# A change to a kernel

A Trainium2 kernel in raw Bass. Each change is traced through the code before it is run; then its result is given, and at the end why.

## The inputs

From the reference program:

~~~python
D_MODEL = 1024
BATCH = 1
SEQ = 512
DEPTH = 1
GLA_HEADS = 4
GLA_DK = 128
GLA_DV = 256
GLA_GATE_RANK = 16
GLA_TAU = 16.0
GLA_CHUNK = 64
NSA_HEADS = 8
NSA_GROUPS = 2
NSA_REP = NSA_HEADS // NSA_GROUPS
NSA_DH = 64
NSA_CMP_LEN = 32
NSA_CMP_STRIDE = 16
NSA_SLC_LEN = 64
NSA_N_SEL = 16
NSA_WINDOW = 512
NSA_Q_BLOCK = 128
D_FF = 2816
RMS_EPS = 1e-6
NEG = -1e30
GLA_QK_W = GLA_HEADS * GLA_DK
GLA_V_W = GLA_HEADS * GLA_DV
NSA_Q_W = NSA_HEADS * NSA_DH
NSA_KV_W = NSA_GROUPS * NSA_DH
NSA_GATE_W = NSA_HEADS * 3
IN_SPLITS = (GLA_QK_W, GLA_QK_W, GLA_V_W, GLA_V_W, GLA_GATE_RANK,
             NSA_Q_W, NSA_KV_W, NSA_KV_W, NSA_KV_W, NSA_KV_W, NSA_KV_W, NSA_KV_W,
             NSA_GATE_W, D_MODEL, D_MODEL)
IN_WIDTH = 4 * GLA_QK_W // 2 + 2 * GLA_V_W + GLA_GATE_RANK + NSA_Q_W + 6 * NSA_KV_W + NSA_GATE_W + 2 * D_MODEL
GRID_W = 64
D_MIX = D_MODEL
D_CONV = D_MIX // 2
D_ATTN = D_MIX - D_CONV
HEAD_DIM = 64
N_HEADS = D_ATTN // HEAD_DIM
CONV_WIDTH = 31
def setup_inputs(seed=0):
    out = dict(first_inputs(seed))
    for name, value in second_inputs(seed + 1).items():
        if name != "x":
            out[name + "_2"] = value
    return out
def setup_inputs(seed=0):
    import zlib
    import numpy as np
    out = dict(_drawn_inputs(seed))
    spreads = {}
    factors = {'nsa_cmp_pe_k': 8.0,
     'norm1_g_2': 8.0,
     'q_norm_g_2': 8.0,
     'k_norm_g_2': 8.0,
     'rpb_2': 8.0,
     'dw_bias_2': 20.001,
     'conv_ln_g_2': 29.197,
     'conv_ln_b_2': 31.276,
     'norm2_g_2': 5.865}
    for name, (base, spread) in spreads.items():
        noise = np.random.default_rng([zlib.crc32(name.encode()), seed]).standard_normal(out[name].shape)
        drawn = base * np.exp(spread * noise) if base else spread * noise
        out[name] = jnp.asarray(drawn.astype(out[name].dtype))
    for name, factor in factors.items():
        out[name] = (out[name] * factor).astype(out[name].dtype)
    return out
~~~

## The kernel

This version passes the check below. Parts that the changes do not touch are left out, as marked.

~~~python
from contextlib import ExitStack
import numpy as np
import concourse.bass as bass
from concourse import mybir
ALU = mybir.AluOpType
ACT = mybir.ActivationFunctionType
F32 = mybir.dt.float32
F32R = mybir.dt.float32r
I32 = mybir.dt.int32
AX = mybir.AxisListType
P = 128
S = 512
TT = S // P
D = 1024
KD = D // P
FF = 2816
KF = FF // P
EPS = 1e-6
NEG = -1e30
GH, DK, DV, RANK, TAU, CH = 4, 128, 256, 16, 16.0, 64
NCH = S // CH
NH, NG, DH = 8, 2, 64
NR = NH // NG
CL, CST = 32, 16
NCMP = (S - CL) // CST + 1
NCP = 32
GATE_ROW = 32
GW, GR, NAC = 64, 8, 16
NACH = 16
QC = 16
KC = 32
TAPS = 31
HP = TAPS // 2
# ... lines 34 to 41 stand in the diff
CB = 8
CW = CB * P
NBANK = 4
class Phase:
    def __init__(self, name, nt, k, c0, t0, b0):
        self.name, self.nt, self.k, self.c0, self.t0, self.b0 = name, nt, k, c0, t0, b0
# ... lines 48 to 51 left out
        self.nc4 = len(self.starts4)
# ... lines 53 to 58 left out
    def last_chunk(self, tile):
        return self.chunk_of(tile, self.k - 1)[0] + 1
# ... lines 61 to 67 left out
PH, NCHUNK, NTILE, NBLOCK = plan()
# ... lines 69 to 116 left out
def two_blocks_kernel(nc, A):
    with ExitStack() as ctx:
        def sb(name, shape, dt=F32, scope=ctx):
            return scope.enter_context(nc.sbuf_tensor(name, shape, dt))
        sems = {}
        def sem(name):
            if name not in sems:
                sems[name] = ctx.enter_context(nc.semaphore(name))
            return sems[name]
        xT = sb("xT", [P, KD, S])
# ... lines 127 to 129 left out
        aH = sb("aH", [P, KD, S], F32R)
        aL = sb("aL", [P, KD, S], F32R)
# ... lines 132 to 136 left out
        nr = sb("nr", [P, S])
# ... lines 138 to 140 left out
        pj = sb("pj", [P, 35, S], F32, sc1)
        kcT = sb("kcT", [P, NCP], F32, sc1)
        vcS = sb("vcS", [NG * NCP, P], F32, sc1)
# ... lines 144 to 146 left out
        hid = sb("hid", [P, 2, NCMP], F32, sc1)
        w2k = sb("w2k", [P, DH], F32, sc1)
        w2v = sb("w2v", [P, DH], F32, sc1)
        wa2 = sb("wa2", [RANK, GH * DK], F32, sc1)
# ... lines 151 to 155 left out
        xs = pj[:, 27:35, :].rearrange("p a s -> p (a s)").rearrange("p (t d) -> p t d", t=TT)
        with ExitStack() as gla:
            bT = sb("bT", [P, GH, S], F32, gla)
# ... lines 159 to 163 left out
            attnT = sb("attnT", [P, TT, P], F32, gla)
# ... lines 165 to 187 left out
        with ExitStack() as ffn:
            fH = sb("fH", [P, KF, S], F32R, ffn)
            fL = sb("fL", [P, KF, S], F32R, ffn)
            z2T = sb("z2T", [P, KD, S], F32, ffn)
        with ExitStack() as sc2:
# ... lines 193 to 196 left out
            bt = sb("bt", [P, NH, GR, BM], F32, sc2)
# ... lines 198 to 201 left out
            s2, p2 = sp2[:, 0:3], sp2[:, 3:6]
            vst = sp2[:, 0:TT]
            pT2 = sb("pT2", [P, 2, GR * KC], F32, sc2)
            nm2 = sb("nm2", [P, 16], F32, sc2)
            rs2 = sb("rs2", [P, 16], F32, sc2)
            spread = sb("spread", [NACH, NACH * DH], F32, sc2)
            o2 = nt_[:].rearrange("p (i d) -> p i d", i=TT)
        with ExitStack() as last:
            os_ = sb("os_", [P, TT, D], F32, last)
        B = [ctx.enter_context(nc.psum_tensor(f"bank{i}", [P, S], F32)) for i in range(8)]
        def cst(name):
            at, w = CT_AT[name]
            return ct[:, at:at + w]
        def vec(name, i=0):
            return pv[:, PV_AT[name] + i:PV_AT[name] + i + 1]
        ident, ones = cst("ident"), cst("ones")
        biasg = [cst("bias0"), cst("bias1")]
        biasc = cst("biasc").rearrange("p (i g n) -> p i g n", g=NG, n=NCP)
        maskc = cst("maskc").rearrange("p (i g n) -> p i g n", g=NG, n=NCP)
        maskn = cst("maskn").rearrange("p (i c) -> p i c", c=KC)
        GROUPS = [(g, br, i) for g in range(NG) for br in range(2) for i in range(TT)]
        NST = len(GROUPS)
        NSQ = NST + 1
        STEPS2 = [(pp, hf, i) for pp in range(2) for hf in range(2) for i in range(TT)]
        NS2 = len(STEPS2)
# ... lines 227 to 232 stand in the diff
        MBANK = (1, 7)
# ... lines 234 to 240 stand in the diff
                sp.dma_start(raw[:, c_slot, :], A["w"][:, bass.ds(block0 * P, CW)])\
                    .then_inc(sem(f"w_landed{c_slot}"), 16)
            for p in PH.values():
                n4 = p.nt // 4
                if p.c0 == 0:
                    for j in range(4):
                        load(j % 2, j - 1 if j >= 2 else None, p.starts4[j])
                with sp.Fori(1 if p.c0 == 0 else 0, n4) as it:
                    for j in range(p.nc4):
                        load((p.c0 + j) % 2, it * p.nc4 + (p.c0 + j - 1), it * p.blocks4 + (p.b0 + p.starts4[j]))
# ... lines 251 to 260 stand in the diff
                pool.wait_ge(sem("w_hi"), n)
                pool.tensor_tensor(wL[:, c_slot, :], raw[:, c_slot, :], wH[:, c_slot, :].bitcast(F32),
                                   ALU.subtract).then_inc(sem("w_lo"), 1)
            def lows(c0, c1):
                with pool.Fori(0, (c1 - c0) // 2) as it:
                    for j in range(2):
                        low((c0 + j) % 2, it * 2 + (c0 + j + 1))
                if (c1 - c0) % 2:
                    low((c1 - 1) % 2, c1)
            def add_residual(name):
                for kt in range(KD):
                    pool.wait_ge(sem(name + "_mul"), kt + 1)
                    pool.tensor_tensor(xT[:, kt, :], xT[:, kt, :], tmp[:, kt % 2, :], ALU.add).then_inc(sem(name), 1)
# ... lines 274 to 298 left out
            pool.wait_ge(sem("gla_fin"), 2 * GH)
# ... lines 300 to 305 left out
            pool.memset(bt[:], 0.0).then_inc(sem("bt_zero"), 1)
# ... lines 307 to 321 left out
            pool.wait_ge(sem("bt_landed"), 16 * QC)
# ... lines 323 to 332 left out
        def _(act):
            act.dma_start(ct[:], A["ct"]).then_inc(sem("ct_landed"), 16)
            act.dma_start(pv[:], A["pv"]).then_inc(sem("pv_landed"), 16)
            act.dma_start(wa2[:], A["wa2"]).then_inc(sem("small_landed"), 16)
# ... lines 337 to 340 left out
            for name, dst in (("w2k", w2k), ("w2v", w2v)):
                for g in range(NG):
                    act.dma_start(dst[g * DH:(g + 1) * DH], A[name]).then_inc(sem("small_landed"), 16)
            act.preload_act_table_set("natural_log_exp_and_others")
            def high(c_slot, landed, used):
                act.wait_ge(sem(f"w_landed{c_slot}"), landed)
                if used is not None:
                    act.wait_ge(sem("chunk_done"), used)
                act.activation(wH[:, c_slot, :], raw[:, c_slot, :], ACT.Copy).then_inc(sem("w_hi"), 1)
            def ahead(p, j, it=0, last=False):
                if last and p.c0 + p.nc4 * (p.nt // 4 - 1) + j + 2 >= NCHUNK:
                    act.wait_ge(sem("chunk_done"), it * p.nc4 + (p.c0 + j + 1))
                    return
                s = (p.c0 + j) % 2
                n = (p.c0 + j) // 2 + 2
                act.wait_ge(sem(f"w_landed{s}"), it * (p.nc4 * 8) + 16 * n)
                act.wait_ge(sem("chunk_done"), it * p.nc4 + (p.c0 + j + 1))
                act.activation(wH[:, s, :], raw[:, s, :], ACT.Copy).then_inc(sem("w_hi"), 1)
            def ahead_beside(p, j, it, per):
                s = (p.c0 + j) % 2
                act.wait_ge(sem(f"w_landed{s}"), it * (per * 8) + 16 * ((p.c0 + j) // 2 + 2))
                act.wait_ge(sem("chunk_done"), it * per + (p.c0 + j + 1))
                act.activation(wH[:, s, :], raw[:, s, :], ACT.Copy).then_inc(sem("w_hi"), 1)
            def gemm(p, evict=None, mid=None):
                def body(it, tiles, base, last=False, mid=None):
                    q = 0
                    for t in range(tiles):
                        while q < p.last_chunk(t):
                            ahead(p, base * p.nc4 // 4 + q, it, last)
                            q += 1
                        if mid is not None and t == 1:
                            mid()
                        if evict is not None:
                            evict(it, base + t)
                n4 = p.nt // 4
                if mid is not None:
                    body(0, 4, 0, mid=mid)
                    with act.Fori(1, n4) as it:
                        body(it, 4, 0)
                elif p.name == PHASES[-1][0]:
                    with act.Fori(0, n4 - 1) as it:
                        body(it, 4, 0)
                    body(n4 - 1, 4, 0, True)
                else:
                    with act.Fori(0, n4) as it:
                        body(it, 4, 0)
                if p.nt % 4:
                    body(0, p.nt % 4, n4 * 4)
# ... lines 389 to 394 left out
            def rsqrt(n, rows=P, r=nr):
                act.wait_ge(sem("nx_ready"), n)
                act.activation(r[0:rows, :], nx[0:rows, :], ACT.Ln).then_inc(sem("ln_ready"), 1)
                act.wait_ge(sem("ln_ready"), n)
                act.activation(r[0:rows, :], r[0:rows, :], ACT.Exp, scale=-0.5).then_inc(sem("nr_ready"), 1)
            def high_of_x(use, gain, ready=None, norm=None):
                for kt in range(KD):
                    if ready is not None:
                        act.wait_ge(sem(ready), kt + 1)
                    act.activation(aH[:, kt, :], xT[:, kt, :], ACT.Copy, scale=vec(gain, kt))\
                        .then_inc(sem(use + "_hi"), 1)
                for kt in range(KD if norm is not None else 0):
                    square(norm * KD + kt, lambda: xT[:, kt, :])
            high(0, 16, None)
# ... lines 409 to 432 stand in the diff
                act.wait_ge(sem("gla_head"), h + 1)
                act.activation(qe[:], bh, ACT.Exp, scale=1 / TAU).then_inc(sem("gla_exp"), 1)
                act.activation(ke[:], bh, ACT.Exp, scale=-1 / TAU).then_inc(sem("gla_exp"), 1)
                act.activation(dec[:], bT[:, bass.ds(h, 1), CH - 1::CH], ACT.Exp, scale=1 / TAU)\
                    .then_inc(sem("gla_exp"), 1)
                act.activation(tmp[:], pj[:, bass.ds(h * 2 + GV, 2), :], ACT.Copy).then_inc(sem("gla_v"), 1)
# ... lines 439 to 452 left out
            act.wait_ge(sem("gla_head"), GH + 1)
            act.activation(pj[:, GRR:GRR + KD, :], pj[:, GRR:GRR + KD, :], ACT.Silu).then_inc(sem("r_silu"), 1)
            act.preload_act_table_set("natural_log_exp_and_others")
            act.activation(rs4, bT[:], ACT.Ln).then_inc(sem("gla_rs"), 1)
            act.wait_ge(sem("gla_rs"), 1)
            act.activation(rs4, rs4, ACT.Exp, scale=-0.5).then_inc(sem("gla_rs"), 1)
            with act.Fori(0, NR) as r:
# ... lines 460 to 476 left out
                act.activation(pj[:, bass.ds(r + NQ, 1), :], B[4][:].unsqueeze(1), ACT.Copy).then_inc(sem("nsa_out"), 1)
            act.wait_ge(sem("gla_fin"), 2 * GH)
            for kt in range(KD):
                act.activation(aH[:, kt, :], pj[:, GRR + kt, :], ACT.Copy).then_inc(sem("og_hi"), 1)
            def gate(dst, tiles):
                act.wait_ge(sem("bank_free"), NBANK + PH["mgn"].t0 + tiles)
                act.activation(dst, dst, ACT.Sigmoid).then_inc(sem("gates_mix"), 1)
            gate(sg, KD)
            def gate_and_split():
                gate(sgn, 2 * KD)
                for kt in range(KD // 2):
                    act.activation(onH[:, kt, :], pj[:, NQ + kt, :], ACT.Copy).then_inc(sem("on_hi"), 1)
            gemm(PH["pg"], mid=gate_and_split)
            def high_mix(it, t):
                act.wait_ge(sem("bank_free"), it * 4 + (NBANK + PH["pn"].t0 + t + 1))
# ... lines 492 to 494 left out
            def square_of(p, u, src):
                def after(it, t):
                    square(u * KD + t, lambda: src[:, bass.ds(it * 4 + t, 1), :].rearrange("p o s -> p (o s)"), it,
                           (sem("bank_free"), it * 4 + (NBANK + p.t0 + t + 1)))
# ... lines 499 to 528 left out
            rsqrt(4)
            high_of_x("h3", "g_norm1", "res2", 4)
            p = PH["in2"]
            for t in range(8):
                ahead(p, t)
                if t == 1:
                    rsqrt(5)
# ... lines 536 to 546 stand in the diff
                .then_inc(sem("conv_mul"), 1)
            def taps(it, t, n):
                for u in range(t, t + n):
                    act.wait_ge(sem("conv_add"), it * 6 + u)
                    act.sem_inc(sem("act_held"), 1)
                    act.activation(tmp[:, u % 2, :], up[:, 3, bass.ds(it * 6 + u, S)], ACT.Copy,
                                   scale=pv[:, bass.ds(it * 6 + (w + u), 1)]).then_inc(sem("conv_mul"), 1)
            with act.Fori(0, 4) as it:
                for j in range(2):
                    ahead_beside(p, 8 + j, it, 2)
                    taps(it, 1 + 3 * j, 3)
                    act.wait_ge(sem("bank_free"), it * 2 + (NBANK + p.t0 + 9 + j))
# ... lines 559 to 562 left out
            def spread_values(j):
                act.wait_ge(sem("bank_free"), NBANK + p.t0 + 17 + j)
                if j:
                    act.wait_ge(sem("na_VT"), j)
                for i in range(TT):
                    act.activation(vst[:, i, :].rearrange("p (r c) -> p r c", r=GR),
                                   pk[:, 16 + j, :].rearrange("p (r c) -> p r c", r=GR)[:, :, KEY_BASE[i]:KEY_BASE[i] + KC],
                                   ACT.Copy).then_inc(sem("na_vst"), 1)
            def values(j):
                act.wait_ge(sem("na_VT"), j + 1)
                for b in range(2):
                    act.activation(VS[:, 2 * b:2 * b + 2, :, j * P:(j + 1) * P],
# ... lines 575 to 580 stand in the diff
            taps(0, 29, 2)
            values(0)
            spread_values(1)
            ahead(p, 18)
            values(1)
            act.preload_act_table_set("natural_log_exp_and_others")
            rsqrt(6, NACH, ssum)
# ... lines 588 to 593 left out
            with act.Fori(0, 2) as it:
                def queries_keys(pp):
                    act.activation(q2[:, pp, :].rearrange("p (i r c) -> p i r c", i=TT, r=GR),
                                   pk[:, bass.ds(it * 2 + (pp + 8), 1), :].rearrange("p o (r i c) -> p (o i) r c", r=GR, i=TT),
                                   ACT.Copy, scale=DH ** -0.5).then_inc(sem("na_qk"), 1)
# ... lines 599 to 629 left out
            for j in range(4):
                act.wait_ge(sem("conv_silu"), j + 1)
                act.activation(aH[:, j, :], yT[:, j, :], ACT.Copy).then_inc(sem("conv_hi"), 1)
            n4 = 6 * KD + 4
            gemm(PH["out2c"], lambda it, t: square(n4 + t, lambda: xT[:, bass.ds(it * 4 + t, 1), :].rearrange("p o s -> p (o s)"), it,
                                                   (sem("bank_free"), it * 4 + (NBANK + PH["out2c"].t0 + t + 1))))
# ... lines 636 to 646 stand in the diff
                for t in range(tiles):
                    if mid is not None and t == 2:
                        mid()
                    pe.wait_ge(sem("bank_free"), it * 4 + (p.t0 + base + t + 1))
                    bank = B[(p.t0 + base + t) % NBANK]
                    for k in range(p.k):
                        q, b = p.chunk_of(t, k)
                        q += base * p.nc4 // 4
                        s = (p.c0 + q) % 2
                        if b == 0:
                            pe.wait_ge(sem("w_lo"), it * p.nc4 + (p.c0 + q + 1))
                        if first is not None and t == 0:
                            pe.wait_ge(sem(first), k + 1)
                        hi, lo = wH[:, s, b * P:(b + 1) * P], wL[:, s, b * P:(b + 1) * P]
                        pe.matmul(bank[:], hi, H[:, k, :], start=(k == 0), stop=False)
                        pe.matmul(bank[:], hi, L[:, k, :], start=False, stop=False)
                        mm = pe.matmul(bank[:], lo, H[:, k, :], start=False, stop=(k == p.k - 1))
                        if b == CB - 1 or k == p.k - 1 and p.k != CB // 2:
                            mm.then_inc(sem("chunk_done"), 1)
            def gemm(p, H=aH, L=aL, first=None, mid=None):
                n4 = p.nt // 4
                if first is not None:
                    tile_products(p, 0, 0, 4, H, L, first, mid)
                with pe.Fori(0 if first is None else 1, n4) as it:
                    tile_products(p, it, 0, 4, H, L)
                if p.nt % 4:
                    tile_products(p, 0, n4 * 4, p.nt % 4, H, L)
            def beside(p, it, per, banks, units, ago):
                for u in units:
# ... lines 676 to 678 left out
                    if k == 0:
                        pe.wait_ge(sem("bank_free"), it * per + (NBANK + p.t0 + t - ago))
                        pe.wait_ge(sem("w_lo"), it * per + (p.c0 + t + 1))
                    hi, lo = wH[:, s, k * P:(k + 1) * P], wL[:, s, k * P:(k + 1) * P]
                    pe.matmul(bank[:], hi, aH[:, k, :], start=(k == 0), stop=False)
                    pe.matmul(bank[:], hi, aL[:, k, :], start=False, stop=False)
                    mm = pe.matmul(bank[:], lo, aH[:, k, :], start=False, stop=(k == KD - 1))
                    if k == KD - 1:
                        mm.then_inc(sem("chunk_done"), 1)
            def total(used, bank):
# ... lines 689 to 708 stand in the diff
                for l in range(CL):
                    for g in range(NG):
                        r = slice(g * DH, (g + 1) * DH)
# ... lines 712 to 728 stand in the diff
                pe.wait_ge(sem("gla_head"), h + 1)
                pe.wait_ge(sem("gla_v"), h + 1)
                for t in range(TT):
                    for e in range(2):
                        mm = pe.transpose(B[t // 2][:, (t % 2) * DV + e * P:(t % 2) * DV + (e + 1) * P],
                                          tmp[:, e, t * P:(t + 1) * P], ident)
                mm.then_inc(sem("gla_vT"), 1)
                at = [0]
                def gate_products():
                    n = R_UNITS[at[0]]
                    first = sum(R_UNITS[:at[0]])
# ... lines 740 to 775 left out
            pe.wait_ge(sem("gla_head"), GH + 1)
            kT = (pj[:, KST, :], pj[:, KWT, :])
            vv = (vsS, vwS)
            with pe.Fori(0, NR) as r:
# ... lines 780 to 792 left out
                for k in range(NSQ + 2):
                    if k < NST:
                        g, br, i = GROUPS[k]
                        row = slice(g * DH, (g + 1) * DH)
                        if k < NG:
                            pe.wait_ge(sem("cmp_read"), r * NG + k + 1)
# ... lines 799 to 840 left out
            pe.wait_ge(sem("bank_free"), NBANK + PH["pg"].t0)
# ... lines 842 to 881 left out
            pe.wait_ge(sem("spread_landed"), 16)
# ... lines 883 to 887 left out
            pe.wait_ge(sem("bank_free"), NBANK + PH["out2n"].t0)
# ... lines 889 to 933 left out
                pe.wait_ge(sem("ln_add"), 3)
                pe.matmul(B[4][:], ones, ssum[:], start=True, stop=True).then_inc(sem("sum_ready"), 1)
            tile_products(p, 0, 0, 4, aH[:, KD // 2:], aL[:, KD // 2:], None, total_channels)
            tile_products(p, 0, 4, 4, aH[:, KD // 2:], aL[:, KD // 2:], None, lambda: total(6 * KD + 4, B[5]))
# ... lines 938 to 951 stand in the diff
            def link(ins):
                chain[0] += 1
                ins.then_inc(sem("dve_link"), 1)
                dve.wait_ge(sem("dve_link"), chain[0])
            dve.memset(nr[:, 0:1], 0.0).then_inc(sem("bank_free"), NBANK)
# ... lines 957 to 969 left out
            def add_square(n, it=0):
                dve.wait_ge(sem("sq_ready"), it * 4 + (n + 1))
                dve.wait_ge(sem("sq_used"), it * 4 + n)
                dve.tensor_tensor(ssum[:], ssum[:], sq[:, n % 2, :], ALU.add).then_inc(sem("sq_used"), 1)
            def norm(sums, n, bank):
                dve.wait_ge(sem("sum_ready"), sums)
                dve.tensor_scalar(nx[:], bank[:], 1.0 / D, EPS, ALU.mult, ALU.add).then_inc(sem("nx_ready"), 1)
# ... lines 977 to 986 left out
            def evict(p, write, groups=None):
                def body(it, base, tiles):
                    for t in range(tiles):
                        dve.wait_ge(sem("chunk_done"), it * p.nc4 + (p.c0 + base * p.nc4 // 4 + p.last_chunk(t)))
                        write(it, base + t, B[(p.t0 + base + t) % NBANK])
                n4 = p.nt // 4 if groups is None else groups
                with dve.Fori(0, n4) as it:
                    body(it, 0, 4)
                if groups is None and p.nt % 4:
                    body(0, n4 * 4, p.nt % 4)
            def normed_to(dst):
                def write(it, t, bank):
                    dve.tensor_tensor(dst[:, bass.ds(it * 4 + t, 1), :], bank[:].unsqueeze(1), nr[:].unsqueeze(1), ALU.mult)\
                        .then_inc(sem("bank_free"), 1)
                return write
            def copy_and_square(dst, u):
                def write(it, t, bank):
                    dve.tensor_scalar(dst[:, bass.ds(it * 4 + t, 1), :], bank[:], 1.0, None, ALU.mult).then_inc(sem("bank_free"), 1)
                    add_square(u * KD + t, it)
                return write
# ... lines 1007 to 1013 stand in the diff
            clear_sum(0)
# ... lines 1015 to 1045 stand in the diff
                dve.wait_ge(sem("chunk_done"), it * per + (p.c0 + t + 1))
                dve.tensor_tensor(pj[:, bass.ds(it * per + (first + t), 1), :], bank[:].unsqueeze(1), nr[:].unsqueeze(1), ALU.mult)\
                    .then_inc(sem("bank_free"), 1)
            def gate_tile(h, t):
                beside(PH["r"], h, 2, t, B[3], GRR)
            with dve.Fori(0, GH) as h:
                bh = bT[:, bass.ds(h, 1), :].rearrange("p o (n c) -> p (o n) c", c=CH)
# ... lines 1053 to 1058 left out
                dve.tensor_tensor(ke[:], pj[:, bass.ds(h + GK, 1), :], ke[:], ALU.mult).then_inc(sem("gla_qk"), 1)
                dve.wait_ge(sem("gla_exp"), h * 4 + 4)
                dve.tensor_tensor(kd[:], pj[:, bass.ds(h + GK, 1), :], kd[:], ALU.mult).then_inc(sem("gla_qk"), 1)
# ... lines 1062 to 1078 left out
                dve.tensor_scalar(pj[:, bass.ds(h + GK, 1), :], B[1][:].unsqueeze(1), vec("gla_g", 1), None, ALU.mult).then_inc(sem("gla_raw"), 1)
# ... lines 1080 to 1083 left out
            dve.wait_ge(sem("gla_head"), GH + 1)
            dve.wait_ge(sem("gates_ready"), 1)
            gview = gates[:].rearrange("p i (g r b) -> p r b i g", g=NG, r=NR)
            with dve.Fori(0, NR) as r:
                for g in range(NG):
                    dve.wait_ge(sem("cmp_s"), r * NG + g + 1)
                    dve.tensor_tensor(scS[:, :, g, :], B[2 + g][:, 0:TT * NCP].rearrange("p (i n) -> p i n", n=NCP),
                                      biasc[:, :, g, :], ALU.add).then_inc(sem("cmp_read"), 1)
                for k in range(NSQ + 1):
# ... lines 1093 to 1102 left out
                    if k == 0:
                        dve.wait_ge(sem("cmp_read"), r * NG + NG)
# ... lines 1105 to 1108 left out
                    if k == 2:
                        dve.wait_ge(sem("cmp_exp"), r + 1)
                        dve.tensor_reduce(rsum[:, 2], scS[:], AX.X, ALU.add).then_inc(sem("cmp_dve"), 1)
# ... lines 1112 to 1145 left out
                dve.tensor_tensor(oav, oav, otv, ALU.add).then_inc(sem("nsa_dve"), 1)
# ... lines 1147 to 1150 left out
                dve.tensor_tensor(oav, oav, otv, ALU.add).then_inc(sem("nsa_acc"), 1)
                dve.wait_ge(sem("gla_fin"), 2 * GH)
# ... lines 1153 to 1155 left out
            def times_gate(it, t, bank):
                s_ = sg[:, bass.ds(it * 4 + t, 1), :]
                dve.tensor_tensor(s_, bank[:], s_, ALU.mult).then_inc(sem("bank_free"), 1)
# ... lines 1159 to 1164 left out
            def add_gated(it, t, bank):
                dve.wait_ge(sem("bank_free"), it * 4 + (NBANK + PH["pn"].t0 + t - 1))
# ... lines 1167 to 1170 left out
                dve.tensor_tensor(s_, s_, tmp[:, t % 2, :].unsqueeze(1), ALU.add).then_inc(sem("bank_free"), 1)
# ... lines 1172 to 1174 left out
            dve.wait_ge(sem("bank_free"), NBANK + PH["pn"].t0)
# ... lines 1176 to 1197 left out
                        dve.wait_ge(sem("chunk_done"), it * 4 + (p.c0 + 2 * j + 1))
                        dve.wait_ge(sem(tag + "_fL"), it * 2 + (j + 1))
                        dve.tensor_tensor(sq[:, j, :], B[(p.t0 + 2 * j) % NBANK][:], nr[:], ALU.mult)\
                            .then_inc(sem("bank_free"), 1)
                        dve.wait_ge(sem("bank_free"), it * 4 + (NBANK + p.t0 + 2 * j + 1))
                        dve.sem_inc(sem(tag + "_gate"), 1)
                        dve.wait_ge(sem("chunk_done"), it * 4 + (p.c0 + 2 * j + 2))
                        dve.tensor_tensor(tmp[:, j, :], B[(p.t0 + 2 * j + 1) % NBANK][:], nr[:], ALU.mult)\
                            .then_inc(sem("bank_free"), 1)
                        dve.wait_ge(sem("bank_free"), it * 4 + (NBANK + p.t0 + 2 * j + 2))
# ... lines 1208 to 1234 left out
            def taps(it, t0, n):
                for t in range(t0, t0 + n):
                    for j in range(3):
                        w = PV_AT["dw"] + j * TAPS
                        dve.wait_ge(sem("conv_step"), it * 18 + (3 * (t - 1) + j + 1))
                        dve.scalar_tensor_tensor(yT[:, j, :], up[:, j, bass.ds(it * 6 + t, S)],
                                                 pv[:, bass.ds(it * 6 + (w + t), 1)], yT[:, j, :],
                                                 ALU.mult, ALU.add).then_inc(sem("conv_step"), 1)
            p = PH["in2"]
            def out_of_psum(it, t, bank):
                dve.wait_ge(sem("chunk_done"), it * 2 + (p.c0 + t + 1))
                dve.tensor_tensor(pk[:, bass.ds(it * 2 + t, 1), :], bank[:].unsqueeze(1), nr[:].unsqueeze(1), ALU.mult)\
                    .then_inc(sem("bank_free"), 1)
            with dve.Fori(0, 2) as two:
                for j in range(4):
                    dve.wait_ge(sem("chunk_done"), two * 4 + (p.c0 + 8 + j + 1))
                    dve.tensor_tensor(pk[:, bass.ds(two * 4 + (8 + j), 1), :], B[(p.t0 + j) % NBANK][:].unsqueeze(1),
                                      nr[:].unsqueeze(1), ALU.mult).then_inc(sem("bank_free"), 1)
                    for t in range(1 + 3 * j, 4 + 3 * j):
                        for c in range(3):
                            w = PV_AT["dw"] + c * TAPS
                            dve.wait_ge(sem("conv_step"), two * 36 + (3 * (t - 1) + c + 1))
                            dve.scalar_tensor_tensor(yT[:, c, :], up[:, c, bass.ds(two * 12 + t, S)],
                                                     pv[:, bass.ds(two * 12 + (w + t), 1)], yT[:, c, :],
                                                     ALU.mult, ALU.add).then_inc(sem("conv_step"), 1)
# ... lines 1260 to 1263 left out
            dve.tensor_scalar(nx[0:NACH, :], B[4][0:NACH, :], 1.0 / DH, EPS, ALU.mult, ALU.add).then_inc(sem("nx_ready"), 1)
# ... lines 1265 to 1315 left out
            for j in range(1, 4):
                if j > 1:
                    dve.wait_ge(sem("ln_add"), j - 1)
                dve.tensor_tensor(ssum[:], yT[:, 0, :] if j == 1 else ssum[:], yT[:, j, :], ALU.add).then_inc(sem("ln_add"), 1)
            def add_to_x(it, t, bank):
                x_ = xT[:, bass.ds(it * 4 + t, 1), :]
                dve.tensor_tensor(x_, bank[:].unsqueeze(1), x_, ALU.add).then_inc(sem("bank_free"), 1)
# ... lines 1323 to 1326 left out
            def attention_part(t):
                dve.wait_ge(sem("chunk_done"), p.c0 + t // 2 + 1)
                dve.tensor_tensor(xT[:, t, :], B[(p.t0 + t) % NBANK][:], xT[:, t, :], ALU.add).then_inc(sem("bank_free"), 1)
# ... lines 1330 to 1343 left out
            dve.tensor_scalar(nx[:], B[5][:], 1.0 / S, EPS, ALU.mult, ALU.add).then_inc(sem("nx_ready"), 1)
            newton(7)
            dve.wait_ge(sem("ln_cen"), 4)
            for j in range(4):
                dve.tensor_tensor(yT[:, j, :], yT[:, j, :], nr[:], ALU.mult).then_inc(sem("conv_val"), 1)
# ... lines 1349 to 1351 left out
            clear_sum(7)
            dve.wait_ge(sem("bank_free"), NBANK + PH["out2c"].t0)
            evict(PH["out2c"], add_and_square)
            for kt in range(KD):
# ... lines 1356 to 1366 stand in the diff
    def blocks(w):
        k, n = w.shape[0] // P, w.shape[1] // P
        return w.reshape(k, P, n, P).transpose(1, 2, 0, 3).reshape(P, -1)
    w = f["w_in"]
    z = np.zeros((D, P), np.float32)
    gw = 3 * NH
    at = np.cumsum([0, GH * DK, GH * DK, GH * DV, GH * DV, RANK, NH * DH] + 6 * [NG * DH] + [gw, D, D])
    sec = [w[:, at[i]:at[i + 1]] for i in range(len(at) - 1)]
# ... lines 1375 to 1381 stand in the diff
    stream = np.concatenate(
        [blocks(a) for a in (in1, sec[13], sec[14], f["w_proj_gla"], pn, f["w_out"],
                             pairs(f["w_ffn_gate"], f["w_ffn_up"]), f["w_ffn_down"],
                             f["w_in_2"], f["w_out_2"][D // 2:], f["w_out_2"][:D // 2], pairs(f["w_gate_2"], f["w_up_2"]), f["w_down_2"])]
        + [np.zeros((P, CW), np.float32)], 1)
# ... lines 1387 to 1417 left out
~~~

## The check

Each version is built for the chip and then run in the instruction-level simulator with its race detector on. The run must end, and the outputs must be finite and agree with the reference within bounds. A version can fail by a data race, a semaphore race, a deadlock, NaN or inf, wrong values, a read of memory that it has not written, or a refusal by the build. The simulator fills memory that was never written with NaN and refuses most reads of bytes that still belong to an earlier tile.

## Change 1, to the kernel above

~~~diff
--- before.py
+++ after.py
@@ -34,8 +34,9 @@
 BM = 2 * KC - QC
 RB_R, RB_C = 2 * GR - 1, 2 * NAC - 1
 KEY_BASE = [min(max(QC * i - NAC // 2, 0), GW - KC) for i in range(4)]
-GV, GQ, GK, MISC, NQ = 0, 8, 12, 16, 17
-KCT, VCT, VST, VWT, KST, KWT, GRR = 21, 22, 23, 24, 25, 26, 27
+GV, GQ, GK, MISC = 0, 8, 12, 16
+KCT, VCT, VST, VWT, KST, KWT, NQ, GRR = 17, 18, 19, 20, 21, 22, 23, 27
+IN1_EARLY, IN1_FIRST = 12, 15
 PHASES = [("in1", GRR, KD), ("r", KD, KD), ("mgn", 2 * KD, KD), ("pg", KD, KD), ("pn", KD, KD // 2),
           ("out1", KD, KD), ("gu1", 2 * KF, KD), ("dn1", KD, KF),
           ("in2", 20, KD), ("out2n", KD, KD // 2), ("out2c", KD, KD // 2), ("gu2", 2 * KF, KD), ("dn2", KD, KF)]
@@ -227,6 +228,10 @@
         def upd_bank(c):
             half = (c // 2) % 2
             return (B[6], B[7], B[4], B[2])[2 * (c // 4) + c % 2][:, half * DV:(half + 1) * DV]
+        OUT_AFTER = [[t] + ([3 + t] if t else []) for t in range(4)] + [[KD - 1]]
+        OUT_ORDER = [kt for a in OUT_AFTER for kt in a]
+        OUT_BANK = {kt: 4 + n % 4 for n, kt in enumerate(OUT_ORDER)}
+        ALPHA_BANK = (4, 5, 4, 6)
         R_UNITS = (4, 4, 5, 3)
         M_START, M_STEP, M_END = 3, (2, 2, 1, 1), 5
         M_OUT = (3, 9, 14)
@@ -234,7 +239,8 @@
         block = ctx.enter_context(nc.Block())
         @block.sync
         def _(sp):
-            sp.dma_start(xs, A["x"].rearrange("(t p) d -> p t d", p=P)).then_inc(sem("x_landed"), 16)
+            for t in range(TT):
+                sp.dma_start(xs[:, t, :], A["x"][t * P:(t + 1) * P, :]).then_inc(sem(f"x_landed{t}"), 16)
             def load(c_slot, c_wait, block0):
                 if c_wait is not None:
                     sp.wait_ge(sem("w_lo"), c_wait)
@@ -251,10 +257,11 @@
                 for j in range(p.nt % 4):
                     c = n4 * 4 + j
                     load((p.c0 + c) % 2, p.c0 + c - 1, p.b0 + c * CB)
-            sp.wait_ge(sem("out_even"), KD // 2)
-            sp.wait_ge(sem("out_odd"), KD // 2)
-            sp.dma_start(A["out"].rearrange("(t p) d -> p t d", p=P), os_[:]).then_inc(sem("stored"), 16)
-            sp.wait_ge(sem("stored"), 16)
+            for kt in OUT_ORDER:
+                sp.wait_ge(sem("out_odd" if kt % 2 else "out_even"), kt // 2 + 1)
+                c = slice(kt * P, (kt + 1) * P)
+                sp.dma_start(A["out"].rearrange("(t p) d -> p t d", p=P)[:, :, c], os_[:, :, c]).then_inc(sem("stored"), 16)
+            sp.wait_ge(sem("stored"), 16 * KD)
         @block.gpsimd
         def _(pool):
             def low(c_slot, n):
@@ -409,24 +416,44 @@
             high(1, 16, None)
             act.wait_ge(sem("pv_landed"), 16)
             high_of_x("h1", "g_mix_pre", "xT_ready", 0)
-            gemm(PH["in1"], mid=lambda: rsqrt(1))
+            def group(p, base, tiles=4):
+                for q in range(tiles * p.nc4 // 4):
+                    ahead(p, base * p.nc4 // 4 + q)
+            p = PH["in1"]
+            ahead(p, 0)
+            ahead(p, 1)
+            rsqrt(1)
+            ahead(p, 2)
+            ahead(p, 3)
+            with act.Fori(1, 3) as it:
+                for j in range(4):
+                    ahead(p, j, it)
             act.wait_ge(sem("gate_T"), 1)
             act.activation(gates[:], B[6][:].rearrange("p (t c) -> p t c", t=TT)[:, :, GATE_ROW:GATE_ROW + 3 * NH],
                            ACT.Sigmoid).then_inc(sem("gates_ready"), 1)
+            group(p, 12)
             act.wait_ge(sem("cmp_hid"), 1)
             for i in range(2):
                 act.activation(hid[:, i, :], B[7][:, i * 64:i * 64 + NCMP], ACT.Silu).then_inc(sem("hid_ready"), 1)
             act.preload_act_table_set("natural_log_exp_and_others")
-            act.wait_ge(sem("alpha_z"), GH)
-            for h in range(GH):
+            def log_gate(h):
+                act.wait_ge(sem("alpha_z"), h + 1)
                 if h >= 2:
                     act.wait_ge(sem("b_ready"), h - 1)
                 lnb = tmp[:, h % 2, :]
-                act.activation(lnb, B[h][:], ACT.Abs, bias=vec("b_alpha", h)).then_inc(sem("la_act"), 1)
+                act.activation(lnb, B[ALPHA_BANK[h]][:], ACT.Abs, bias=vec("b_alpha", h)).then_inc(sem("la_act"), 1)
                 act.wait_ge(sem("la_act"), 3 * h + 1)
                 act.activation(lnb, lnb, ACT.Exp, scale=-1.0).then_inc(sem("la_act"), 1)
                 act.wait_ge(sem("la_act"), 3 * h + 2)
                 act.activation(lnb, lnb, ACT.Ln, bias=1.0).then_inc(sem("la_act"), 1)
+            log_gate(0)
+            log_gate(1)
+            group(p, 16)
+            group(p, 20)
+            log_gate(2)
+            log_gate(3)
+            group(p, 24, 3)
+            act.wait_ge(sem("bank_free"), NBANK + PH["r"].t0)
             act.wait_ge(sem("b_ready"), GH)
             with act.Fori(0, GH) as h:
                 bh = bT[:, bass.ds(h, 1), :]
@@ -536,11 +563,6 @@
             act.wait_ge(sem("bank_free"), NBANK + p.t0 + 8)
             for j in range(4):
                 act.activation(pk[:, 4 + j, :], pk[:, 4 + j, :], ACT.Sigmoid).then_inc(sem("glu_sig"), 1)
-            act.wait_ge(sem("bt_zero"), 1)
-            for c in range(QC):
-                act.dma_start(bt[c::QC, :, :, c + 1:c + 1 + RB_C].rearrange("p h r c -> p (h r) c"), A["rpb"])\
-                    .then_inc(sem("bt_landed"), 16)
-            act.dma_start(spread[:], A["spread"]).then_inc(sem("spread_landed"), 16)
             w = PV_AT["dw"] + 3 * TAPS
             act.wait_ge(sem("conv_in"), 4)
             act.activation(yT[:, 3, :], up[:, 3, 0:S], ACT.Identity, scale=pv[:, w:w + 1], bias=vec("dw_bias", 3))\
@@ -575,6 +597,11 @@
                                    B[6 + b][:].rearrange("p (i v d) -> p i v d", i=2, v=2), ACT.Copy).then_inc(sem("na_VS"), 1)
             ahead(p, 16)
             taps(0, 25, 2)
+            act.wait_ge(sem("bt_zero"), 1)
+            for c in range(QC):
+                act.dma_start(bt[c::QC, :, :, c + 1:c + 1 + RB_C].rearrange("p h r c -> p (h r) c"), A["rpb"])\
+                    .then_inc(sem("bt_landed"), 16)
+            act.dma_start(spread[:], A["spread"]).then_inc(sem("spread_landed"), 16)
             ahead(p, 17)
             taps(0, 27, 2)
             spread_values(0)
@@ -636,11 +663,21 @@
             act.preload_act_table_set("natural_log_exp_and_others")
             high_of_x("h4", "g_norm2")
             swiglu(PH["gu2"], "ff2", 8)
-            gemm(PH["dn2"])
-            for kt in range(0, KD, 2):
-                act.wait_ge(sem("outT"), kt + 1)
-                act.activation(os_[:, :, kt * P:(kt + 1) * P], B[4 + kt % 4][:].rearrange("p (t d) -> p t d", t=TT), ACT.Copy)\
-                    .then_inc(sem("out_even"), 1)
+            p = PH["dn2"]
+            def token_major(kts):
+                for kt in kts:
+                    if kt % 2 == 0:
+                        act.wait_ge(sem("outT"), OUT_ORDER.index(kt) + 1)
+                        act.activation(os_[:, :, kt * P:(kt + 1) * P], B[OUT_BANK[kt]][:].rearrange("p (t d) -> p t d", t=TT),
+                                       ACT.Copy).then_inc(sem("out_even"), 1)
+            with act.Fori(0, 1) as it:
+                for j in range(p.nc4):
+                    ahead(p, j, it)
+            for t in range(4):
+                for q in range(3):
+                    ahead(p, 3 * t + q, 1, True)
+                token_major(OUT_AFTER[t])
+            token_major(OUT_AFTER[4])
         @block.tensor
         def _(pe):
             def tile_products(p, it, base, tiles, H, L, first=None, mid=None):
@@ -689,20 +726,24 @@
                 pe.wait_ge(sem("sq_used"), used)
                 pe.matmul(bank[:], ones, ssum[:], start=True, stop=True).then_inc(sem("sum_ready"), 1)
             pe.wait_ge(sem("ct_landed"), 16)
-            pe.wait_ge(sem("x_landed"), 16)
-            for kt in range(KD):
-                if kt >= 4:
-                    pe.wait_ge(sem("xT_ready"), kt - 3)
-                for t in range(TT):
-                    mm = pe.transpose(B[4 + kt % 4][:, t * P:(t + 1) * P], xs[:, t, kt * P:(kt + 1) * P], ident)
-                mm.then_inc(sem("xT_psum"), 1)
-            pe.wait_ge(sem("xT_ready"), KD)
-            gemm(PH["in1"], first="h1_lo", mid=lambda: total(KD, B[4]))
-            pe.wait_ge(sem("bank_free"), NBANK + PH["r"].t0)
+            for t in range(TT):
+                pe.wait_ge(sem(f"x_landed{t}"), 16)
+                for kt in range(KD):
+                    mm = pe.transpose(B[kt][:, t * P:(t + 1) * P], xs[:, t, kt * P:(kt + 1) * P], ident)
+                    if t == TT - 1:
+                        mm.then_inc(sem("xT_psum"), 1)
+            p = PH["in1"]
+            def group(g, tiles=4, **kw):
+                tile_products(p, 0, 4 * g, tiles, aH, aL, **kw)
+            group(0, first="h1_lo", mid=lambda: total(KD, B[4]))
+            with pe.Fori(1, 3) as it:
+                tile_products(p, it, 0, 4, aH, aL)
+            pe.wait_ge(sem("bank_free"), NBANK + p.t0 + 8)
             for tile, bank, name in ((VST, B[4], "v_T"), (VWT, B[5], "v_T"), (MISC, B[6], "gate_T")):
                 for t in range(TT):
                     mm = pe.transpose(bank[:, t * P:(t + 1) * P], pj[:, tile, t * P:(t + 1) * P], ident)
                 mm.then_inc(sem(name), 1)
+            group(3)
             pe.wait_ge(sem("small_landed"), 16 * 9)
             pe.wait_ge(sem("kin_ready"), 4)
             for i, w1 in enumerate((w1k, w1v)):
@@ -712,17 +753,27 @@
                         mm = pe.matmul(B[7][r, i * 64:i * 64 + NCMP], w1[r, l, :], kin[i][r, l, :],
                                        start=(l == 0), stop=(l == CL - 1))
             mm.then_inc(sem("cmp_hid"), 1)
-            for h in range(GH):
-                pe.matmul(B[h][:], wa2[:, h * DK:(h + 1) * DK], pj[0:RANK, MISC, :], start=True, stop=True)\
+            def log_gate(h):
+                pe.matmul(B[ALPHA_BANK[h]][:], wa2[:, h * DK:(h + 1) * DK], pj[0:RANK, MISC, :], start=True, stop=True)\
                     .then_inc(sem("alpha_z"), 1)
+            pe.wait_ge(sem("v_S"), 2)
+            log_gate(0)
+            log_gate(1)
+            group(4)
             pe.wait_ge(sem("hid_ready"), 2)
-            pe.wait_ge(sem("v_S"), 2)
+            pe.wait_ge(sem("gates_ready"), 1)
+            pe.wait_ge(sem("b_ready"), 2)
             for g in range(NG):
                 r = slice(g * DH, (g + 1) * DH)
-                pe.matmul(B[4][r, 0:NCMP], w2k[r, :], hid[r, 0, :], start=True, stop=True)
-                mm = pe.matmul(B[5 + g][0:NCMP, 0:DH], hid[r, 1, :], w2v[r, :], start=True, stop=True)
+                pe.matmul(B[6][r, 0:NCMP], w2k[r, :], hid[r, 0, :], start=True, stop=True)
+                mm = pe.matmul(B[(7, 5)[g]][0:NCMP, 0:DH], hid[r, 1, :], w2v[r, :], start=True, stop=True)
             mm.then_inc(sem("cmp_kv"), 1)
+            group(5)
+            log_gate(2)
             pe.wait_ge(sem("cmp_out"), 1 + NG)
+            log_gate(3)
+            group(6, 3)
+            pe.wait_ge(sem("bank_free"), NBANK + PH["r"].t0)
             pe.wait_ge(sem("b_ready"), GH)
             pe.wait_ge(sem("attn_zero"), 1)
             with pe.Fori(0, GH) as h:
@@ -938,14 +989,23 @@
             gemm(PH["out2c"], first="conv_lo")
             gemm(PH["gu2"], first="h4_lo", mid=lambda: total(7 * KD + 4, B[4]))
             pe.wait_ge(sem("ff2_fL"), KF + 2)
-            gemm(PH["dn2"], fH, fL)
-            for kt in range(KD):
-                pe.wait_ge(sem("bank_free"), NBANK + PH["dn2"].t0 + kt + 1)
-                if kt >= 4:
-                    pe.wait_ge(sem("out_odd" if kt % 2 else "out_even"), kt // 2 - 1)
-                for t in range(TT):
-                    mm = pe.transpose(B[4 + kt % 4][:, t * P:(t + 1) * P], xT[:, kt, t * P:(t + 1) * P], ident)
-                mm.then_inc(sem("outT"), 1)
+            p = PH["dn2"]
+            with pe.Fori(0, 1) as it:
+                tile_products(p, it, 0, 4, fH, fL)
+            def token_major(kts):
+                for kt in kts:
+                    n = OUT_ORDER.index(kt)
+                    pe.wait_ge(sem("bank_free"), NBANK + p.t0 + kt + 1)
+                    if n >= 4:
+                        before = OUT_ORDER[n - 4]
+                        pe.wait_ge(sem("out_odd" if before % 2 else "out_even"), before // 2 + 1)
+                    for t in range(TT):
+                        mm = pe.transpose(B[OUT_BANK[kt]][:, t * P:(t + 1) * P], xT[:, kt, t * P:(t + 1) * P], ident)
+                    mm.then_inc(sem("outT"), 1)
+            for t in range(4):
+                tile_products(p, 0, 4 + t, 1, fH, fL)
+                token_major(OUT_AFTER[t])
+            token_major(OUT_AFTER[4])
         @block.vector
         def _(dve):
             chain = [0]
@@ -1007,7 +1067,7 @@
             dve.wait_ge(sem("pv_landed"), 16)
             for kt in range(KD):
                 dve.wait_ge(sem("xT_psum"), kt + 1)
-                dve.tensor_copy(xT[:, kt, :], B[4 + kt % 4][:]).then_inc(sem("xT_ready"), 1)
+                dve.tensor_copy(xT[:, kt, :], B[kt][:]).then_inc(sem("xT_ready"), 1)
                 if kt:
                     low_of_x("h1", "g_mix_pre", kt - 1)
             low_of_x("h1", "g_mix_pre", KD - 1)
@@ -1015,31 +1075,52 @@
             for kt in range(KD):
                 add_square(kt)
             norm(1, 1, B[4])
-            evict(PH["in1"], normed_to(pj))
-            dve.wait_ge(sem("bank_free"), NBANK + PH["r"].t0)
+            p = PH["in1"]
+            def group(g, tiles=4):
+                for t in range(4 * g, 4 * g + tiles):
+                    dve.wait_ge(sem("chunk_done"), p.c0 + t + 1)
+                    slot = t + IN1_FIRST if t < IN1_EARLY else t - IN1_EARLY
+                    dve.tensor_tensor(pj[:, slot, :], B[(p.t0 + t) % NBANK][:], nr[:], ALU.mult)\
+                        .then_inc(sem("bank_free"), 1)
+            with dve.Fori(0, 2) as it:
+                for t in range(4):
+                    dve.wait_ge(sem("chunk_done"), it * 4 + (p.c0 + t + 1))
+                    dve.tensor_tensor(pj[:, bass.ds(it * 4 + (IN1_FIRST + t), 1), :], B[(p.t0 + t) % NBANK][:].unsqueeze(1),
+                                      nr[:].unsqueeze(1), ALU.mult).then_inc(sem("bank_free"), 1)
+            dve.wait_ge(sem("bank_free"), NBANK + p.t0 + 8)
             for i, (tile, pe_name) in enumerate(((KCT, "pe_k"), (VCT, "pe_v"))):
                 for a in range(CL // CST):
                     src = pj[:, tile, a * CST:a * CST + NCMP * CST].rearrange("p (n b) -> p b n", b=CST)
                     pos = pv[:, PV_AT[pe_name] + a * CST:PV_AT[pe_name] + (a + 1) * CST].unsqueeze(2)\
                         .to_broadcast([P, CST, NCMP])
                     dve.tensor_tensor(kin[i][:, a * CST:(a + 1) * CST, :], src, pos, ALU.add).then_inc(sem("kin_ready"), 1)
+            group(2)
             dve.wait_ge(sem("v_T"), 2)
             dve.tensor_copy(vsS[:], B[4][:].rearrange("p (t c) -> p t c", t=TT)).then_inc(sem("v_S"), 1)
             dve.tensor_copy(vwS[:], B[5][:].rearrange("p (t c) -> p t c", t=TT)).then_inc(sem("v_S"), 1)
-            dve.wait_ge(sem("cmp_kv"), 1)
-            link(dve.memset(kcT[:], 0.0))
-            link(dve.memset(vcS[:], 0.0))
-            dve.tensor_copy(kcT[:, 0:NCMP], B[4][:, 0:NCMP]).then_inc(sem("cmp_out"), 1)
-            for g in range(NG):
-                dve.tensor_copy(vcS[g * NCP:g * NCP + NCMP, g * DH:(g + 1) * DH], B[5 + g][0:NCMP, 0:DH])\
-                    .then_inc(sem("cmp_out"), 1)
-            dve.memset(attnT[:], 0.0).then_inc(sem("attn_zero"), 1)
-            for h in range(GH):
+            group(3)
+            def log_gate(h):
                 dve.wait_ge(sem("la_act"), 3 * h + 3)
-                link(dve.tensor_scalar(bT[:, h, :], B[h][:], vec("b_alpha", h), 0.0, ALU.add, ALU.min))
+                link(dve.tensor_scalar(bT[:, h, :], B[ALPHA_BANK[h]][:], vec("b_alpha", h), 0.0, ALU.add, ALU.min))
                 link(dve.tensor_tensor(bT[:, h, :], bT[:, h, :], tmp[:, h % 2, :], ALU.subtract))
                 dve.tensor_tensor_scan(bT[:, h, :], cst("reset"), bT[:, h, :], 0.0, ALU.mult, ALU.add)\
                     .then_inc(sem("b_ready"), 1)
+            log_gate(0)
+            log_gate(1)
+            dve.memset(attnT[:], 0.0).then_inc(sem("attn_zero"), 1)
+            group(4)
+            link(dve.memset(kcT[:], 0.0))
+            link(dve.memset(vcS[:], 0.0))
+            dve.wait_ge(sem("cmp_kv"), 1)
+            dve.tensor_copy(kcT[:, 0:NCMP], B[6][:, 0:NCMP]).then_inc(sem("cmp_out"), 1)
+            for g in range(NG):
+                dve.tensor_copy(vcS[g * NCP:g * NCP + NCMP, g * DH:(g + 1) * DH], B[(7, 5)[g]][0:NCMP, 0:DH])\
+                    .then_inc(sem("cmp_out"), 1)
+            group(5)
+            log_gate(2)
+            log_gate(3)
+            group(6, 3)
+            dve.wait_ge(sem("bank_free"), NBANK + PH["r"].t0)
             dve.wait_ge(sem("b_ready"), GH)
             dve.wait_ge(sem("attn_zero"), 1)
             def beside(p, it, per, t, bank, first):
@@ -1356,11 +1437,19 @@
                 low_of_x("h4", "g_norm2", kt)
             norm(8, 8, B[4])
             swiglu(PH["gu2"], "ff2")
-            evict(PH["dn2"], add_to_x)
-            for kt in range(1, KD, 2):
-                dve.wait_ge(sem("outT"), kt + 1)
-                dve.tensor_copy(os_[:, :, kt * P:(kt + 1) * P], B[4 + kt % 4][:].rearrange("p (t d) -> p t d", t=TT))\
-                    .then_inc(sem("out_odd"), 1)
+            p = PH["dn2"]
+            def token_major(kts):
+                for kt in kts:
+                    if kt % 2:
+                        dve.wait_ge(sem("outT"), OUT_ORDER.index(kt) + 1)
+                        dve.tensor_copy(os_[:, :, kt * P:(kt + 1) * P], B[OUT_BANK[kt]][:].rearrange("p (t d) -> p t d", t=TT))\
+                            .then_inc(sem("out_odd"), 1)
+            for t in range(KD):
+                dve.wait_ge(sem("chunk_done"), p.c0 + (t // 4) * p.nc4 + p.last_chunk(t % 4))
+                dve.tensor_tensor(xT[:, t, :], B[(p.t0 + t) % NBANK][:], xT[:, t, :], ALU.add).then_inc(sem("bank_free"), 1)
+                if t >= 4:
+                    token_major(OUT_AFTER[t - 4])
+            token_major(OUT_AFTER[4])
 def lay_out(inputs):
     f = {k: np.asarray(v) for k, v in inputs.items()}
     f = {k: (v[0] if k != "x" else v[0]) for k, v in f.items()}
@@ -1375,7 +1464,8 @@
     misc = np.concatenate([sec[4], z[:, :GATE_ROW - RANK], sec[12], z[:, :P - GATE_ROW - gw]], 1)
     nq = sec[5].reshape(D, NG, NR, DH).transpose(0, 2, 1, 3).reshape(D, NH * DH)
     k_c, v_c, k_s, v_s, k_w, v_w = sec[6:12]
-    in1 = np.concatenate([sec[2], sec[0], sec[1], misc, nq, k_c, v_c, v_s, v_w, k_s, k_w, sec[3]], 1)
+    in1 = np.concatenate([sec[2], sec[0], sec[1], misc, k_c, v_c, v_s, v_w, k_s, k_w, nq], 1)
+    in1 = np.concatenate([in1[:, IN1_FIRST * P:], in1[:, :IN1_FIRST * P], sec[3]], 1)
     pn = f["w_proj_nsa"].reshape(NG, NR, DH, D).transpose(1, 0, 2, 3).reshape(NH * DH, D)
     def pairs(g, u):
         return np.stack([g.reshape(D, KF, P), u.reshape(D, KF, P)], 2).reshape(D, 2 * FF)
~~~

### Trace

1. Hunks in order.
 - Constants: NQ becomes 23, KCT..KWT become 17..22, and IN1_EARLY=12 and IN1_FIRST=15 are added.
 - Bank tables: OUT_AFTER, OUT_ORDER, OUT_BANK (B[4..7]) and ALPHA_BANK (4,5,4,6).
 - sync: x arrives in four DMAs on `x_landed0..3`; the store becomes eight column DMAs.
 - scalar: in1 is split into groups with `log_gate` between; the `bt`/`spread` DMAs move later; dn2 is interleaved with copies into `os_`.
 - tensor: x transposes use B[0..7]; in1 is split, with `log_gate` and the compression products moved; dn2 is interleaved with output transposes.
 - vector: matching evictions, `kcT`/`vcS`, `log_gate`, and the dn2 eviction with odd `os_` copies.
 - lay_out: in1 columns are reordered.

2. Do the columns match the slots? The first concat has widths 8,4,4,1,six of 1,4 = 27 tiles, and k_c,v_c,v_s,v_w,k_s,k_w sit at 17..22 with nq at 23. Rotation by 15 gives stream tiles 0..11 = slots 15..26 and tiles 12..26 = slots 0..14. The vector line `slot = t + IN1_FIRST if t < IN1_EARLY else t - IN1_EARLY` gives 8→23, 11→26, 12→0, 26→14. They agree. Uses of these slots in left-out lines cannot be checked.

3. x transposes. Bank B[kt] signals `xT_psum` only at t=3, in kt order, so vector reads B[0] while tensor writes later banks. The wait `xT_ready >= KD` is gone. Can in1 tile 0 overwrite B[0] early? Its first matmul waits `h1_lo`. Scalar's `high_of_x` waits `xT_ready`; the body of `low_of_x` is left out, but in vector order it stands after the copy of the next bank. By tile 1 all eight `h1_lo` are met, and `total` into B[4] also waits `sq_used` 8. `xs` is slots 27..34, untouched by in1. Each of the four x landings has its own semaphore.

4. in1 by counts (c0=t0=0, nc4=4). Scalar `ahead` 0..11 prepares chunks 2..13. Tensor runs tiles 0..11, then waits bank_free 12, which vector's Fori(0,2) supplies (4+8). Transposes of slots 19, 20, 16 go to B[4], B[5], B[6]; B[4]'s sum was read by `norm` before any eviction. Scalar reads the gates and prepares chunks 14..17. Tile 12 needs bank_free 13, from vector's group(2), which waits for nothing later. Vector takes v_T, signals v_S, then group(3).

5. Alpha and compression. Tensor's `log_gate(0/1)` into B[4], B[5] follows `v_S` 2. Tile 18 needs chunk 18 from `ahead(16)`; scalar reaches it after two log gates that need only alpha_z 1 and 2, both issued earlier. Tensor then waits hid_ready 2 (B[7]), gates_ready (B[6]) and b_ready 2 (B[5]), and writes B[6], B[7], B[5]. Vector's log gates 0 and 1 come before its group(4), so b_ready 2 arrives, and cmp_kv comes after tensor's group(4). `log_gate(2)` reuses B[4] after b_ready 2; `log_gate(3)` reuses B[6] after cmp_out 3. Reuse of `tmp[:, h % 2]` is held by `b_ready >= h-1`. Tile 26 needs `ahead(24)`, after scalar log gate 3, which needs alpha_z 4, issued before group(6,3). No cycle. Scalar, tensor and vector then wait for bank_free NBANK+27, so the gated-linear part starts with slots 0..14 written.

6. `bt` and `spread` DMAs. They still wait `bt_zero` and raise bt_landed by 256. Gpsimd waits `bt_landed` 256, but the lines around that wait are left out; whether any in2 `low` stands behind it is not visible.

7. dn2 counts. k=22; tensor signals chunk_done at b==7 and at k==21, so three chunks per tile and nc4=12. Scalar's second group runs 3t+q = 0..11; at j=11 `last` waits chunk_done c0+24, the final count. OUT_ORDER is 0,1,4,2,5,3,6,7. Evens are copied 0,4,2,6. kt=7 (bank 7, after kt=2) waits only out_even 2, which could be 0 and 4. Is that open? kt=6 came just before on the same queue and waited out_even 3, so kt=2's copy is done. The stores wait conservatively too: kt=4 waits 3, kt=5 waits out_odd 3.

8. Which bytes does `os_` occupy? `os_` sits in `with ExitStack() as last:`, a scope opened after `with ExitStack() as ffn:` and sc2 have both closed. Within ffn the first allocation is `fH`, 22×512×4 = 45,056 bytes per partition. Fixed buffers seen: xT, aH, aL 48 KiB, the weight slots raw, wH, wL 24 KiB, plus smaller ones. With pj at 70 KiB and ffn at 104 KiB the sum is already 246 KiB, above the roughly 208 KiB that the Trainium skill gives as usable, so sc1 must have been released before ffn. Hence ffn, sc2 and last reuse the same ground, and `os_` (16,384 bytes) lies over `fH[:, 0:8, :]`.

9. Does anything still read fH when `os_` is written? Formerly the `os_` copies followed all of dn2, since the first transpose came after `gemm(PH["dn2"], fH, fL)`. Now tensor runs `tile_products(p, 0, 4 + t, 1, fH, fL)` and then `token_major(OUT_AFTER[t])`. For t=0: tile 4, transpose kt=0 into B[4], outT=1. Scalar passes `wait_ge(outT, 1)` and writes `os_[:, :, 0:128]`, i.e. bytes t·4096..+512, which are the first 128 columns of fH tiles 0, 2, 4, 6. Tensor meanwhile starts tile 5, whose moving operand is `H[:, k, :]` with k=0..21, and tiles 6 and 7 follow. Tensor waits here are bank_free, w_lo and later out_even for bank reuse; none puts tiles 5..7's reads before the copy. Nor could the copy wait for them, as scalar's `ahead` for tile 6 comes after it. Tensor's later matmuls both race and take output data as activations. Vector's copy of kt=1 does the same beside tile 6.

10. Weighing. The riskiest early work, steps 3 to 5, closes on printed waits. Step 9 does not: `os_` is written over `fH` while three output tiles are still to be multiplied, on every schedule. The values would be wrong as well, but the unordered write against the matmul reads is met first by the race detector. The remaining doubt is the allocator's placement, inferred from the scope order and sizes. Forecast: a data race.

Verdict before the run: it fails with a data race (chance of passing: 10 in 100).

### Result

The version read memory that it had not written, or went out of bounds.

~~~text
RuntimeError: Attempt to read data for sbuf tensor fH (id: 56) accessed memory that's potentially conflicting with
  - os_ (line 121, 
~~~

## Trying a fix

Step 9, on the placement of step 8, found it: the refused read of `fH` (id 56) is a dn2 matmul operand, and the bytes belong to `os_`. Line 121 belongs to `os_`, allocated through `sb`; the message is cut after it. `os_` needs ground outside `fH` and `fL`.

~~~diff
--- before.py
+++ after.py
@@ -208,6 +208,5 @@
             spread = sb("spread", [NACH, NACH * DH], F32, sc2)
             o2 = nt_[:].rearrange("p (i d) -> p i d", i=TT)
-        with ExitStack() as last:
-            os_ = sb("os_", [P, TT, D], F32, last)
+        os_ = z2T[:].rearrange("p a s -> p (a s)").rearrange("p (t d) -> p t d", t=TT)
         B = [ctx.enter_context(nc.psum_tensor(f"bank{i}", [P, S], F32)) for i in range(8)]
         def cst(name):
~~~

`z2T` is allocated beside `fH` and `fL`, and its 8 x 512 floats per partition equal the 4 x 1024 of `os_`, so early copies spare the operands and no space is added. The risk is a left-out use of `z2T` in dn2, or an unordered older use of its bytes; the printed dn2 eviction goes to `xT`, so the first is unlikely. A fault in the final stores could still show. Chance of passing: 85 in 100.

The patched version passed the check.

The pass confirms that the dn2 reads and the early copies no longer share bytes; the patched version was not run on a chip. The patch cures the fault and gives up neither order nor overlap. That no left-out line needs `z2T` in dn2 was a guess, and the pass supports it. No hunk of the change was tested alone.

## Why change 1 failed

The deciding rule stands in the check's text: the simulator "refuses most reads of bytes that still belong to an earlier tile". In the passing kernel the shared bytes were harmless, since the first output transpose stood after `gemm(PH["dn2"], fH, fL)` and every copy waited for a transpose. A chip would be harmed: the matmuls would take output values as activations (not run).

The trace in hindsight. Steps 8 and 9 reach the fault; step 10 picks the wrong class: "the unordered write against the matmul reads is met first by the race detector". That was assumed. The check's text names the refusal of such a read, and step 10 weighed only a race and wrong values.

The printed code also shows a refusal that needs no race. Counted from `p.c0`, scalar prepares chunks 14, 15 and 16 before `token_major(OUT_AFTER[0])`, and chunk 18, tile 6's first, only after the copy of `kt` 0. Scalar's queue is strict FIFO by the Trainium skill, and tensor waits `w_lo` for that chunk, which follows scalar's `w_hi`. So tile 6 reads `fH` after that `os_` write, in order, on every schedule: a certain read of another tile's bytes.

With the copy of `kt` 0 only tile 5 can race. The copies of `kt` 1, 4, 2 and 5 can race with later tiles, as vector's copy of `kt` 1 can with tile 6, whose first chunk does not wait for it. Those of `kt` 3, 6 and 7 follow tile 7, the last. Step 9's general "race" for the later matmuls is too wide for the copy of `kt` 0.

To carry over. When a change moves writes to a buffer earlier, beside work that used to precede them, check whether that buffer's allocation scope reuses the bytes of an operand still being read. Then separate reads ordered after the write, which an ownership check refuses, from unordered ones, which can race and can be refused as well.
